# One transformer block: forget-gate and latent attention, then gated feed-forward

A Trainium2 kernel in raw Bass for eight cores, and a series of changes to it. Each change is traced through the code, then its result is given.

The kernel normalises eight 512-token tiles, projects them to forget-gate keys, values and queries and to compressed latents, and parks these in DRAM scratch tensors such as `KTF`, `VF` and `KVN`. Later phases read the scratch back, build the latent heads, run attention and a gated feed-forward. Work is cut into small closures (`u_V`, `u_K`, `u_kl` and others) that `weave` interleaves with the next tile's preparation; matmuls rotate through seven PSUM banks with `nbank`, and `held` keeps latent banks out of the rotation. Every instruction is recorded by `P.op` with keys that it reads and writes, from which semaphore waits are made. SBUF bytes are reused through `A.at`, which gives a new buffer the recorded accesses of every buffer that it overlaps.

## The inputs

The reference program's inputs, by name, type and shape, before any split over the cores:

~~~text
x: float32 [4, 4096, 2048]
positions: int32 [4, 4096]
g_attn_norm: float32 [1, 2048]
w_in: float32 [1, 2048, 3912]
b_forget: float32 [1, 8]
g_q_lat: float32 [1, 512]
w_uq: float32 [1, 512, 1536]
g_kv_lat: float32 [1, 256]
w_ukv: float32 [1, 256, 2048]
g_out_mla: float32 [1, 1024]
g_out_fox: float32 [1, 1024]
w_out: float32 [1, 2048, 2048]
g_ffn_norm: float32 [1, 2048]
w_gate: float32 [1, 2048, 5632]
w_up: float32 [1, 2048, 5632]
w_down: float32 [1, 5632, 2048]
g_final_norm: float32 [2048]
~~~

## The kernel

This version passes the check below. Parts that the changes do not touch are left out, as marked.

~~~python
import contextlib
import math
import numpy as np
import concourse.bass as bass
import concourse.mybir as mybir
from concourse.bass_utils import run_bass_kernel_spmd
F32 = mybir.dt.float32
BF16 = mybir.dt.bfloat16
I32 = mybir.dt.int32
U8 = mybir.dt.uint8
AF = mybir.ActivationFunctionType
ALU = mybir.AluOpType
AX = mybir.AxisListType
D = 2048
S = 4096
NB = 32
NO = 16
FF = 5632
NCH = FF // 128
EPS = 1e-6
QSCALE = 1.0 / math.sqrt(192.0)
FSCALE = 1.0 / math.sqrt(128.0)
PI = float(np.pi)
NEG = -1.0e30
ARENA_BYTES = 211968
GROUPED = ("c", "ca", "c2", "c3", "cs", "cq0", "cq1", "pos", "rope", "cb", "cl0", "cl1", "cr0", "cr1", "x0a")
ENGS = ("pe", "act", "dve", "pool", "sp")
class Op:
    __slots__ = ("eng", "fn", "deps", "needed", "count", "dma_sem")
    def __init__(self, eng, fn, dma_sem):
        self.eng = eng
        self.fn = fn
        self.deps = []
        self.needed = False
        self.count = None
        self.dma_sem = dma_sem
def _base(k):
    return k[0] if isinstance(k, tuple) else k
class Prog:
    def __init__(self, nc):
        self.nc = nc
        self.ops = {e: [] for e in ENGS}
        self.state = {}
        self.inherit = {}
        self.touch = {}
        self.last_dma = {}
    def op(self, eng, fn, reads=(), writes=(), dma_sem=None):
        o = Op(eng, fn, dma_sem)
        deps = []
# ... lines 50 to 88 left out
    def emit(self):
# ... lines 90 to 97 left out
        with contextlib.ExitStack() as st:
            sems = {n: st.enter_context(nc.semaphore(n)) for n in all_names}
# ... lines 100 to 138 left out
_DTSZ = {F32: 4, BF16: 2, I32: 4, U8: 1}
class Arena:
    def __init__(self, P, arena_ap):
        self.P = P
        self.a = arena_ap
        self.top = 0
        self.live = []
        self.dead = []
        self.uid = 0
        self.peak = 0
        self.cap = ARENA_BYTES
    def alloc(self, name, shape, dt, parts=128):
        self.uid += 1
        name = "%s#%d" % (name, self.uid)
        n = 1
        for s in shape:
            n *= s
        size = (n * _DTSZ[dt] + 63) // 64 * 64
        off = self.top
        self.top += size
        self.peak = max(self.peak, self.top)
        assert self.top <= self.cap, ("SBUF arena overflow", name, self.top)
        inh = []
        for (nm, o, s) in self.dead:
            if o < off + size and off < o + s:
                inh.extend(self.P.touch.get(nm, {}).values())
        self.P.inherit[name] = inh
        self.live.append((name, off, size))
        v = self.a[0:parts, off:off + n * _DTSZ[dt]].bitcast(dt)
        if len(shape) == 2:
            v = v.rearrange("p (a b) -> p a b", a=shape[0])
        elif len(shape) == 3:
            v = v.rearrange("p (a b c) -> p a b c", a=shape[0], b=shape[1])
        return name, v
    def at(self, name, shape, dt, off):
        self.uid += 1
        name = "%s#%d" % (name, self.uid)
        n = 1
        for s in shape:
            n *= s
        size = n * _DTSZ[dt]
        assert off % 64 == 0 and off + size <= ARENA_BYTES, (name, off, size)
        inh = []
        for (nm, o, s) in self.dead + self.live:
            if o < off + size and off < o + s:
                inh.extend(self.P.touch.get(nm, {}).values())
        self.P.inherit[name] = inh
        self.dead.append((name, off, size))
        v = self.a[:, off:off + size].bitcast(dt)
        if len(shape) == 2:
            v = v.rearrange("p (a b) -> p a b", a=shape[0])
        elif len(shape) == 3:
            v = v.rearrange("p (a b c) -> p a b c", a=shape[0], b=shape[1])
        return name, v
    def mark(self):
        return (self.top, len(self.live))
    def release(self, mark):
        top, nl = mark
        self.dead.extend(self.live[nl:])
        del self.live[nl:]
        self.top = top
def build_program():
    nc = bass.Bass("TRN2", target_bir_lowering=False)
    def din(name, shape, dt=F32):
        return nc.dram_tensor(name, list(shape), dt, kind="ExternalInput").ap()
# ... lines 204 to 233 left out
    out_d = nc.dram_tensor("out", [S // 2, D], F32, kind="ExternalOutput").ap()
    def scratch(name, shape, dt=BF16):
        return nc.dram_tensor(name, list(shape), dt, kind="Internal").ap()
    KTM = scratch("s_ktm", [8, 128, S])
    KTF = scratch("s_ktf", [8, 128, S])
    VM = scratch("s_vm", [S, 1024])
    VF = scratch("s_vf", [S, 1024])
    QTN = scratch("s_qtn", [8, 128, S // 2])
    QTP = scratch("s_qtp", [8, 64, S // 2])
    QTF = scratch("s_qtf", [8, 128, S // 2])
    OTS = scratch("s_ots", [16, 128, S // 2])
    KPE = scratch("s_kpe", [64, S])
    ROPE = scratch("s_rope", [3, 32, S], F32)
    CB = scratch("s_cb", [3, 8, NB, 128])
    KVN = scratch("s_kvn", [8, 128, 2, 512])
    QNT = scratch("s_qnt", [4, 128, 4, 512])
    X1S = scratch("s_x1", [NO, 128, D], F32)
    H2S = scratch("s_h2", [8, 128, 16, 128])
    with contextlib.ExitStack() as es:
        arena_t = es.enter_context(nc.sbuf_tensor("arena", [128, ARENA_BYTES], U8))
        ps_all = es.enter_context(nc.psum_tensor("bank", [128, 4096], F32))[:]
        banks = [ps_all[:, i * 512:(i + 1) * 512] for i in range(8)]
        P = Prog(nc)
        A = Arena(P, arena_t[:])
        BK = [("ps", i) for i in range(8)]
        def bf_bank(i):
            return banks[i][:].bitcast(BF16).rearrange("p (a b) -> p a b", a=8)
        def dma(q, out, in_, reads, writes, sem):
            return P.op(q, lambda e: e.dma_start(out=out, in_=in_), reads=reads, writes=writes, dma_sem=sem)
        def mm(out, lhsT, rhs, start, stop, reads, writes):
            return P.op("pe", lambda e: e.matmul(out, lhsT=lhsT, rhs=rhs, start=start, stop=stop), reads=reads, writes=writes)
        def tr(out, in_, reads, writes):
            return P.op("pe", lambda e: e.transpose(out=out, in_=in_, identity=identb), reads=list(reads) + [k_identb], writes=writes)
        def act(out, in_, func, reads, writes, bias=None, scale=None, accum=None):
            kw = {}
            if bias is not None:
                kw["bias"] = bias
            if scale is not None:
                kw["scale"] = scale
            if accum is not None:
                kw["accum_out"] = accum
            return P.op("act", lambda e: e.activation(out=out, in_=in_, func=func, **kw), reads=reads, writes=writes)
        def amul(out, in_, c, reads, writes):
            return P.op("act", lambda e: e.mul(out=out, in_=in_, mul=c), reads=reads, writes=writes)
        def tcopy(eng, out, in_, reads, writes):
            if eng == "act":
                return P.op("act", lambda e: e.copy(out=out, in_=in_), reads=reads, writes=writes)
            return P.op(eng, lambda e: e.tensor_copy(out=out, in_=in_), reads=reads, writes=writes)
        def tt(eng, out, in0, in1, op, reads, writes):
            return P.op(eng, lambda e: e.tensor_tensor(out=out, in0=in0, in1=in1, op=op), reads=reads, writes=writes)
        def ts(eng, out, in0, s1, s2, op0, op1, reads, writes):
            if s2 is None:
                return P.op(eng, lambda e: e.tensor_scalar(out=out, in0=in0, scalar1=s1, scalar2=None, op0=op0), reads=reads, writes=writes)
            return P.op(eng, lambda e: e.tensor_scalar(out=out, in0=in0, scalar1=s1, scalar2=s2, op0=op0, op1=op1), reads=reads, writes=writes)
        def stt(eng, out, in0, scalar, in1, op0, op1, reads, writes):
            return P.op(eng, lambda e: e.scalar_tensor_tensor(out=out, in0=in0, scalar=scalar, in1=in1, op0=op0, op1=op1), reads=reads, writes=writes)
        def memset(eng, ap, val, writes):
            return P.op(eng, lambda e: e.memset(ap, val), writes=writes)
        def finish():
            P.emit()
            build_program.peak = A.peak
            return nc
# ... lines 296 to 298 left out
        k_oneb, oneb = A.alloc("oneb", [1], F32)
        k_hpib, hpib = A.alloc("hpib", [1], F32)
        k_rsa, rstd_att = A.alloc("rstd_att", [NO * 2], F32)
        dma("sp", identf, ident_d, [], [k_identf], "c")
        memset("dve", epsb, EPS, [k_epsb])
        memset("dve", oneb, 1.0, [k_oneb])
        memset("dve", hpib, PI / 2, [k_hpib])
        tcopy("dve", identb, identf, [k_identf], [k_identb])
        cnt_sm = [0]
        k_lnv, lnv_all = A.alloc("lnv", [64], F32)
        def rsqrt_mean(ssq_ap, k_ssq, n_feat, out_ap, k_out, width):
            o = cnt_sm[0] % 2
            cnt_sm[0] += 1
            lnv = lnv_all[:, o * 32:o * 32 + width]
            act(lnv, ssq_ap, AF.Ln, [k_ssq, k_epsb], [(k_lnv, o)], bias=epsb, scale=1.0 / n_feat)
            act(out_ap, lnv, AF.Exp, [(k_lnv, o)], [k_out], scale=-0.5)
        attn_mark = A.mark()
        k_onesb, onesb = A.alloc("onesb", [128], BF16)
        k_flog, flog = A.alloc("flog", [NB, 8], F32)
        k_bfg, bfg = A.alloc("bfg", [8], F32)
        k_if, invf = A.alloc("invf", [1], F32)
        k_dlt, dlt = A.alloc("dlt", [2, NO], F32)
        k_gat, gat = A.alloc("gat", [16], F32)
        k_gq, gq = A.alloc("gq", [4], F32)
        k_gkv, gkv = A.alloc("gkv", [2], F32)
        dma("act", gat, g_attn, [], [k_gat], "cg")
        dma("act", bfg, b_fg.partition_broadcast(128), [], [k_bfg], "ca")
        dma("act", invf, invf_d, [], [k_if], "cf")
        dma("act", dlt, dlt_d.rearrange("p (a n) -> p a n", a=2), [], [k_dlt], "ca")
        dma("act", gq, g_q, [], [k_gq], "ca")
        dma("act", gkv, g_kv, [], [k_gkv], "ca")
        memset("dve", onesb, 1.0, [k_onesb])
        NT = 8
# ... lines 332 to 337 left out
        off_ql = A.live[-1][1]
        k_wfq, wfq = A.alloc("wfq", [8, 16, 128], BF16)
        off_fq = A.live[-1][1]
        k_wfk, wfk = A.alloc("wfk", [8, 16, 128], BF16)
        off_fk = A.live[-1][1]
# ... lines 343 to 345 left out
        off_xs = A.live[-1][1]
        k_sq, sq = A.alloc("sq", [2, 4, 512], BF16)
        off_sq = A.live[-1][1]
        k_rbc, rbc = A.alloc("rbc", [2, 512], F32)
        k_rnat, rnat = A.alloc("rnat", [2, 4], F32)
        k_vst, vst = A.alloc("vst", [4, 512], BF16)
        k_kst, kst = A.alloc("kst", [4, 512], BF16)
        k_lst, lst = A.alloc("lst", [4, 512], BF16)
        k_fac, fac = A.alloc("fac", [512], F32)
        k_pst, pst = A.alloc("pst", [512], F32)
        k_cs, cs = A.alloc("cs", [512], F32)
        off_fac = A.live[-3][1]
        def rope_stages():
            tb0 = off_fq
            k_pi, pos_i = A.at("pos_i", [1024], I32, tb0)
            k_pf, pos_f = A.at("pos_f", [1024], F32, tb0 + 4096)
            k_t1, t1 = A.at("t1", [1024], F32, tb0 + 8192)
            k_kk, kk_ = A.at("kk", [1024], F32, tb0 + 12288)
            k_cos, cosT = A.at("cosT", [1024], F32, tb0 + 16384)
            k_sin, sinT = A.at("sinT", [1024], F32, tb0 + 20480)
            for q in range(4):
                dma("sp", pos_i[q * 32:(q + 1) * 32, :], pos_d[q * 1024:(q + 1) * 1024].partition_broadcast(32), [], [(k_pi, q)], "pos")
            MAGIC = 12582912.0
            C1 = 6.28125
            C2 = 2 * PI - 6.28125
            def r0():
                tcopy("dve", pos_f, pos_i, [(k_pi, q) for q in range(4)], [k_pf])
                ts("dve", pos_f, pos_f, invf, None, ALU.mult, None, [k_pf, k_if], [k_pf])
                ts("dve", t1, pos_f, 1.0 / (2 * PI), MAGIC, ALU.mult, ALU.add, [k_pf], [k_t1])
                ts("dve", kk_, t1, -MAGIC, None, ALU.add, None, [k_t1], [k_kk])
            def r1():
                stt("dve", t1, kk_, -C1, pos_f, ALU.mult, ALU.add, [k_kk, k_pf], [k_t1])
                stt("dve", pos_f, kk_, -C2, t1, ALU.mult, ALU.add, [k_kk, k_t1], [k_pf])
                ts("dve", pos_f, pos_f, -3.1415925, 3.1415925, ALU.max, ALU.min, [k_pf], [k_pf])
                stt("dve", t1, pos_f, -1.0, pos_f, ALU.mult, ALU.max, [k_pf], [k_t1])
            def r2():
                act(cosT, t1, AF.Sin, [k_t1, k_hpib], [k_cos], bias=hpib, scale=-1.0)
                ts("dve", kk_, t1, -PI / 2, None, ALU.add, None, [k_t1], [k_kk])
                stt("dve", t1, kk_, -1.0, kk_, ALU.mult, ALU.max, [k_kk], [k_t1])
            def r3():
                act(sinT, t1, AF.Sin, [k_t1, k_hpib], [k_sin], bias=hpib, scale=-1.0)
                act(kk_, pos_f, AF.Sign, [k_pf], [k_kk])
            def r4():
                tt("dve", sinT, sinT, kk_, ALU.mult, [k_sin, k_kk], [k_sin])
                ts("dve", t1, sinT, -1.0, None, ALU.mult, None, [k_sin], [k_t1])
                for ri, (tl, kt) in enumerate(((cosT, k_cos), (sinT, k_sin), (t1, k_t1))):
                    for q in range(4):
                        dma("sp", ROPE[ri][:, q * 1024:(q + 1) * 1024], tl[q * 32:(q + 1) * 32, :], [kt], [("ROPE", ri, q)], "rope")
            return [r0, r1, r2, r3, r4]
        rope_keys = [("ROPE", ri, q) for ri in range(3) for q in range(4)]
        xst = []
        for c in range(4):
            xst.append(A.at("xst%d" % c, [4, 512], F32, off_fq + 8192 * c))
        for c in range(2):
            xst.append((("xs", c), xs[:, c]))
        for c in range(2):
            xst.append(A.at("xst%d" % (4 + c), [4, 512], F32, off_ql + 8192 * c))
        xst[4] = ((k_xs, 0), xs[:, 0])
        xst[5] = ((k_xs, 1), xs[:, 1])
        def x0_load(t):
            for c in range(4):
                k_, t_ = xst[4 * t + c]
                dma("pool", t_, xT[t][:, c * 4:(c + 1) * 4], [], [k_], "xst%d" % (4 * t + c))
# ... lines 409 to 417 left out
        bkc_ = [0]
        held = set()
        def nbank():
            while bkc_[0] % 7 in held:
                bkc_[0] += 1
            b = bkc_[0] % 7
            bkc_[0] += 1
            return b
        def slot_of(t):
            return t if t < 2 else (t - 1) % 2
        def xbuf(t, c):
            if t < 2:
                return xst[4 * t + c]
            r = c % 2
            return (k_xs, r), xs[:, r]
        def prep_load(t, c):
            k_, t_ = xbuf(t, c)
            dma("sp", t_, xT[t][:, c * 4:(c + 1) * 4], [], [k_], "xs%d" % (c % 2))
        def prep_vec(t, c):
            r = c % 2
            s = slot_of(t)
            kx, xv = xbuf(t, c)
            for kk in range(4):
                k = c * 4 + kk
                ts("dve", hT[:, s, k], xv[:, kk], gat[:, k:k + 1], None, ALU.mult, None, [kx, k_gat], [(k_hT, s, k)])
            xf = xv.rearrange("p a b -> p (a b)")
            act(xf, xf, AF.Square, [kx], [kx])
        def prep_add(t, c):
            r = c % 2
            kx, xv = xbuf(t, c)
            x2 = xv.rearrange("p (a b) c -> p a b c", a=2)
            tt("dve", x2[:, 0], x2[:, 0], x2[:, 1], ALU.add, [kx], [kx])
            tt("dve", sq[:, r, 0], xv[:, 0], xv[:, 1], ALU.add, [kx], [(k_sq, r)])
        def prep_pe(t, c):
            r = c % 2
            s = slot_of(t)
            mm(banks[7], onesb, sq[:, r, 0], c == 0, c == 3, [k_onesb, (k_sq, r)], [BK[7]])
            if c == 3:
                act(rbc[:, s], banks[7], AF.Ln, [BK[7], k_epsb], [(k_rbc, s)], bias=epsb, scale=1.0 / D)
                act(rbc[:, s], rbc[:, s], AF.Exp, [(k_rbc, s)], [(k_rbc, s)], scale=-0.5)
        def prep_nat(t):
            s = slot_of(t)
            b = nbank()
            for blk in range(4):
                mm(banks[b][:, blk:blk + 1], rbc[:, s, blk * 128:(blk + 1) * 128], identf[:, 0:1], True, True, [(k_rbc, s), k_identf], [BK[b]])
            tcopy("dve", rnat[:, s], banks[b][:, 0:4], [BK[b]], [(k_rnat, s)])
        def hk(s):
            return [(k_hT, s, k) for k in range(16)]
        sqc = [0]
        def lat_mm(t, w, kws, nch):
            s = slot_of(t)
            bs = []
            for ch in range(nch):
                b = nbank()
                bs.append(b)
                if ch < nch - (nch % 2):
                    held.add(b)
                for k in range(16):
                    mm(banks[b][:, 0:512], w[:, k, ch * 128:(ch + 1) * 128], hT[:, s, k], k == 0, k == 15, [(k_hT, s, k), kws(k)], [BK[b]])
            return bs
        k_zq, zq = k_lst, lst
        def lat_sq(bs):
            for i, b in enumerate(bs):
                act(zq[:, i], banks[b][:, 0:512], AF.Square, [BK[b]], [(k_zq, i)])
        def lat_norm_a(t, bs, feats):
            s = slot_of(t)
            nb = len(bs)
            b = nbank()
            for i in range(nb):
                mm(banks[b][:, 0:512], onesb, zq[:, i], i == 0, i == nb - 1, [k_onesb, (k_zq, i)], [BK[b]])
            tt("dve", fac, banks[b][:, 0:512], rbc[:, s], ALU.mult, [BK[b], (k_rbc, s)], [k_fac])
            tt("dve", fac, fac, rbc[:, s], ALU.mult, [k_fac, (k_rbc, s)], [k_fac])
            act(fac, fac, AF.Ln, [k_fac, k_epsb], [k_fac], bias=epsb, scale=1.0 / feats)
            act(fac, fac, AF.Exp, [k_fac], [k_fac], scale=-0.5)
        def lat_norm_b(t, bs, g, k_g, dst, dtag):
            s = slot_of(t)
            nb = len(bs)
            tt("dve", fac, fac, rbc[:, s], ALU.mult, [k_fac, (k_rbc, s)], [k_fac])
            for i in range(nb):
                stt("dve", lst[:, i], banks[bs[i]][:, 0:512], g[:, i:i + 1], fac, ALU.mult, ALU.mult, [BK[bs[i]], k_g, k_fac], [(k_lst, i)])
            dma("sp", dst, lst[:, 0:nb], [(k_lst, i) for i in range(nb)], [dtag], "lst")
        kc_ = [0]
        def kslot():
            r = kc_[0] % 4
            kc_[0] += 1
            return r
        def u_kl(t):
            cs_load(t)
            bs = lat_mm(t, wkl, lambda k: (k_wkl, k // 4), 3)
            return u_kl2(t, bs)
        def cs_load(t):
            for i, ri in enumerate((0, 0, 2, 1)):
                dma("sp", cs[i * 32:(i + 1) * 32, :], ROPE[ri][:, t * 512:(t + 1) * 512], rope_keys, [(k_cs, i)], "cs")
        def u_kl2(t, bs):
            s = slot_of(t)
            lat_sq(bs[0:2])
            b = bs[2]
            tt("dve", pst[0:64], banks[b][0:64, 0:512], cs[0:64], ALU.mult, [BK[b], (k_cs, 0), (k_cs, 1)], [k_pst])
            tt("dve", fac[0:64], banks[b][64:128, 0:512], cs[64:128], ALU.mult, [BK[b], (k_cs, 2), (k_cs, 3)], [k_fac])
            tt("dve", pst[0:64], pst[0:64], fac[0:64], ALU.add, [k_pst, k_fac], [k_pst])
            r = kslot()
            tt("dve", kst[0:64, r], pst[0:64], rbc[0:64, s], ALU.mult, [k_pst, (k_rbc, s)], [(k_kst, r)])
            dma("sp", KPE[:, t * 512:(t + 1) * 512], kst[0:64, r], [(k_kst, r)], [("KPE", t)], "kst%d" % r)
            return bs
        def u_kln(t, bs):
            lat_norm_a(t, bs[0:2], 256)
        def u_klm(t, bs):
            lat_norm_b(t, bs[0:2], gkv, k_gkv, KVN[t], ("KVN", t))
        def u_ql(t):
            bs = lat_mm(t, wql, lambda k: k_wql, 4)
            lat_sq(bs)
            return bs
        def u_qln(t, bs):
            lat_norm_a(t, bs, 512)
        def u_qlm(t, bs):
            lat_norm_b(t, bs, gq, k_gq, QNT[t // 2], ("QNT", t // 2))
        vc_ = [0]
        def u_V(t, blk, j):
            s = slot_of(t)
            n = t * 4 + blk
            b = nbank()
            for k in range(16):
                mm(banks[b][:, 0:344], hT[:, s, k, blk * 128:(blk + 1) * 128], wvf[:, j, k], k == 0, k == 15, [(k_hT, s, k), (k_wvf, j)], [BK[b]])
            v = vc_[0] % 4
            vc_[0] += 1
            rs = rnat[:, s, blk:blk + 1]
            w = 344 if j < 2 else 336
            if j == 1:
                ts("dve", vst[:, v, 0:w], banks[b][:, 0:w], rs, None, ALU.mult, None, [BK[b], (k_rnat, s)], [(k_vst, v)])
            else:
                act(vst[:, v, 0:w], banks[b][:, 0:w], AF.Identity, [BK[b], (k_rnat, s)], [(k_vst, v)], scale=rs)
            if j == 2:
                ts("dve", flog[:, n, :], banks[b][:, 336:344], rs, None, ALU.mult, None, [BK[b], (k_rnat, s)], [(k_flog, n)])
            dma("sp", VF[n * 128:(n + 1) * 128, j * 344:j * 344 + w], vst[:, v, 0:w], [(k_vst, v)], [("VF", n, j)], "vst%d" % v)
        def u_K(t, h):
            s = slot_of(t)
            b = nbank()
            for k in range(16):
                mm(banks[b][:, 0:512], wfk[:, h, k], hT[:, s, k], k == 0, k == 15, [(k_hT, s, k), (k_wfk, h)], [BK[b]])
            r = kslot()
            tt("dve", kst[:, r], banks[b][:, 0:512], rbc[:, s], ALU.mult, [BK[b], (k_rbc, s)], [(k_kst, r)])
            dma("sp", KTF[h][:, t * 512:(t + 1) * 512], kst[:, r], [(k_kst, r)], [("KTF", h, t)], "kst%d" % r)
        def u_Q(t, h):
            s = slot_of(t)
            g = t // 2
            b = nbank()
            for k in range(16):
                mm(banks[b][:, 0:512], wfq[:, h, k], hT[:, s, k], k == 0, k == 15, [(k_hT, s, k), (k_wfq, h)], [BK[b]])
            r = kslot()
            stt("dve", kst[:, r], banks[b][:, 0:512], FSCALE, rbc[:, s], ALU.mult, ALU.mult, [BK[b], (k_rbc, s)], [(k_kst, r)])
            dma("sp", QTF[h][:, g * 512:(g + 1) * 512], kst[:, r], [(k_kst, r)], [("QTF", h, g)], "kst%d" % r)
        def kq_units(t):
            st = {}
            u = [lambda: st.__setitem__("kl", u_kl(t)), lambda: u_K(t, 0), lambda: u_kln(t, st["kl"])]
            u += [lambda: u_K(t, 1), lambda: u_klm(t, st["kl"]), lambda: u_K(t, 2), lambda: (u_K(t, 3), held.clear())]
            u += [lambda h=h: u_K(t, h) for h in range(4, 8)]
            return u
        def own_units(t):
            st = {}
            u = [lambda: st.__setitem__("ql", u_ql(t)), lambda: u_Q(t, 0), lambda: u_qln(t, st["ql"])]
            u += [lambda: u_Q(t, 1), lambda: u_qlm(t, st["ql"]), lambda: u_Q(t, 2), lambda: (u_Q(t, 3), held.clear())]
            u += [lambda h=h: u_Q(t, h) for h in range(4, 8)]
            return u
        def tile_units(t):
            u = [lambda b=b, j=j: u_V(t, b, j) for b in range(4) for j in range(3)]
            return u + kq_units(t) + (own_units(t) if t % 2 == 0 else [])
        def prep_units(t):
            def both(*fs):
                return lambda: [f(*a) for f, a in fs]
            return [both((prep_load, (t, 0)), (prep_load, (t, 1))),
                    both((prep_vec, (t, 0)),),
                    both((prep_add, (t, 0)), (prep_vec, (t, 1)), (prep_load, (t, 2))),
                    both((prep_add, (t, 1)), (prep_load, (t, 3)), (prep_pe, (t, 0))),
                    both((prep_vec, (t, 2)), (prep_pe, (t, 1))),
                    both((prep_add, (t, 2)), (prep_vec, (t, 3))),
                    both((prep_add, (t, 3)), (prep_pe, (t, 2))),
                    both((prep_pe, (t, 3)),),
                    both((prep_nat, (t,)),)]
        def weave(main, side):
            n, m = len(main), len(side)
            j = 0
            for i, f in enumerate(main):
                while j < m and j * n <= i * m:
                    side[j]()
                    j += 1
                f()
            while j < m:
                side[j]()
                j += 1
        def prep_first(t):
            for c in range(4):
                prep_vec(t, c)
                prep_add(t, c)
                prep_pe(t, c)
            prep_nat(t)
        prep_first(0)
        for b in range(4):
            u_V(0, b, 0)
        prep_first(1)
        rst = rope_stages()
        k_wql, wql = A.at("wql2", [16, 512], BF16, off_ql)
        dma("pool", wql, w_ql, [], [k_wql], "wql")
        vlist = [(1, b, 0) for b in range(4)] + [(t, b, j) for j in range(1, 3) for t in range(2) for b in range(4)]
        for vi, (t, b, j) in enumerate(vlist):
            u_V(t, b, j)
            if vi % 3 == 2 and rst:
                rst.pop(0)()
        k_wfq, wfq = A.at("wfq2", [8, 16, 128], BF16, off_fq)
        for h in range(8):
            dma("pool", wfq[:, h], w_fq[h], [], [(k_wfq, h)], "wfq%d" % h)
        for f in kq_units(0):
            f()
        for f in kq_units(1):
            f()
        weave(own_units(0), prep_units(2))
        for t in range(2, NT - 1):
            weave(tile_units(t), prep_units(t + 1))
        lu = tile_units(NT - 1)
        for f in lu[:17]:
            f()
        o_ = off_xs
        k_trif, trif = A.at("trif", [128], F32, o_)
        k_onesf, onesf = A.at("onesf", [128], F32, o_ + 512)
        dma("pool", trif, tri_d, [], [k_trif], "c2")
        dma("pool", onesf, ones_d, [], [k_onesf], "c2")
        o_ = off_kl
        k_wkn, wkn = A.at("wkn", [2, 1024], BF16, o_)
        k_wkv, wkv = A.at("wkv", [2, 1024], BF16, o_ + 4096)
        k_wuqn, wuqn = A.at("wuqn", [4, 1024], BF16, o_ + 8192)
        k_wuqp, wuqp = A.at("wuqp", [4, 1024], BF16, o_ + 16384)
        k_kvn, kvn = A.at("kvn", [8, 2, 512], BF16, o_ + 24576)
# ... lines 649 to 662 left out
        for t in range(NT):
            dma("pool", kvn[:, t], KVN[t], [("KVN", t)], [(k_kvn, t)], "wfq%d" % t)
        for g in range(4):
            dma("pool", qnt[:, g], QNT[g], [("QNT", g)], [(k_qnt, g)], "qnt%d" % g)
        for sl in range(2):
            memset("dve", Vb[sl][:, :, 128:130], 1.0, [(kV[sl], "ones")])
# ... lines 669 to 688 left out
        dma("pool", maskF, maskF_d.rearrange("p (a b c) -> p a b c", a=2, b=2), [], [k_maskF], "c4")
        dma("sp", maskM, maskM_d.rearrange("p (a b c) -> p a b c", a=2, b=2), [], [k_maskM], "c3")
        flog_keys = [(k_flog, n) for n in range(NB)]
        tt("dve", z, flog, bfg.unsqueeze(1).broadcast_to([128, NB, 8]), ALU.add, flog_keys + [k_bfg], [k_z])
        ts("dve", z, z, -80.0, None, ALU.max, None, [k_z], [k_z])
        act(lpos, z, AF.Exp, [k_z], [k_l], scale=-1.0)
        act(lpos, lpos, AF.Ln, [k_l, k_oneb], [k_l], bias=oneb, scale=1.0)
        def own_v(ap):
            return ap.rearrange("p (g o i) h -> p g o i h", g=4, o=2)[:, :, 0]
        def oth_v(ap):
            return ap.rearrange("p (g o i) h -> p g o i h", g=4, o=2)[:, :, 1]
        def g4(ap):
            return ap.rearrange("p (g i) h -> p g i h", g=4)
        def c_chain1():
            lflat = lpos.rearrange("p n h -> p (n h)")
            bt, bo = nbank(), nbank()
            mm(banks[bt][:, 0:256], trif, lflat, True, True, [k_trif, k_l], [BK[bt]])
            mm(banks[bo][:, 0:256], onesf, lflat, True, True, [k_onesf, k_l], [BK[bo]])
            tcopy("dve", tbc.rearrange("p n h -> p (n h)"), banks[bo][:, 0:256], [BK[bo]], [k_tb])
            tcopy("dve", negc.rearrange("p n h -> p (n h)"), banks[bt][:, 0:256], [BK[bt]], [k_negc])
            tt("dve", g4(psum_), own_v(tbc), oth_v(tbc), ALU.add, [k_tb], [k_ps])
            memset("dve", Sx[:, 0, :], 0.0, [(k_Sx, 0)])
            for a in range(1, NO):
                tt("dve", Sx[:, a, :], Sx[:, a - 1, :], psum_[:, a - 1, :], ALU.add, [(k_Sx, a - 1), k_ps], [(k_Sx, a)])
            sxk = [(k_Sx, a) for a in range(NO)]
            for o, view, oview in ((0, own_v, oth_v), (1, oth_v, own_v)):
                dv = g4(dlt[:, o, :].unsqueeze(2).broadcast_to([128, NO, 8]))
                tt("dve", view(pre), oview(tbc), dv, ALU.mult, [k_tb, k_dlt], [(k_pre, o)])
                tt("dve", view(pre), view(pre), g4(Sx), ALU.add, [(k_pre, o)] + sxk, [(k_pre, o)])
            tt("dve", negc, negc, pre, ALU.add, [k_negc, (k_pre, 0), (k_pre, 1)], [k_negc])
            for g in range(4):
                tt("dve", biasg[:, g], negc, Sx[:, 4 * g:4 * g + 1, :].broadcast_to([128, NB, 8]), ALU.subtract, [k_negc] + sxk, [(k_bg, g)])
                tt("dve", dg[:, :, 8 * g:8 * g + 8], negc[:, 8 * g:8 * g + 8, :].rearrange("p i h -> p h i"),
                   Sx[:, 4 * g:4 * g + 1, :].broadcast_to([128, 8, 8]).rearrange("p i h -> p h i"), ALU.subtract, [k_negc] + sxk, [(k_dg, g)])
            act(wrel.rearrange("p (g i) h -> p g h i", g=4), dg.rearrange("p h (g o i) -> p g h o i", g=4, o=2)[:, :, :, 0], AF.Exp, [(k_dg, g) for g in range(4)], [k_wr], scale=-1.0)
        def c_chain2():
            for j in range(2):
                b = nbank()
                P.op("pe", lambda e, b=b, j=j: e.transpose(out=banks[b][:, 0:128], in_=dg[:, 4 * j:4 * j + 4].rearrange("p h n -> p (h n)"), identity=identf),
                     reads=[(k_dg, g) for g in range(4)] + [k_identf], writes=[BK[b]])
                tcopy("dve", dgT[:, j], banks[b][:, 0:128], [BK[b]], [(k_dgT, j)])
            dk = [(k_dgT, 0), (k_dgT, 1)]
            tcopy("dve", dp[:, 0], dgT, dk, [(k_dp, 0)])
            tt("dve", dr, dgT, dp[:, 0], ALU.subtract, dk + [(k_dp, 0)], [k_dr])
            tcopy("dve", dp[:, 1], dr, [k_dr], [(k_dp, 1)])
            tt("dve", dr, dr, dp[:, 1], ALU.subtract, [k_dr, (k_dp, 1)], [k_dr])
            tcopy("dve", dp[:, 2], dr, [k_dr], [(k_dp, 2)])
            for part in range(3):
                for j in range(2):
                    dma("sp", CB[part][4 * j:4 * j + 4].rearrange("h n t -> (h n) t"), dp[:, part, j], [(k_dp, part)], [("CB", part, j)], "cb")
        c_chain1()
        for f in lu[17:]:
            f()
        c_chain2()
        o_ = off_fk
        k_cl, cl = A.at("cl", [2, S], BF16, o_)
        k_Q1, QT1 = A.at("QT1", [S // 2], BF16, o_ + 16384)
        k_QP, QP = A.at("QP", [2, S // 2], BF16, o_ + 20480)
        k_gout, gout = A.at("gout", [D], F32, o_ + 28672)
        k_PT, PT = A.at("PT", [8, 512], BF16, o_ + 36864)
        k_sq2, osq = A.at("osq", [512], F32, o_ + 45056)
        k_obf, obf = A.at("obf", [2, 4, 128], BF16, o_ + 47104)
        o_ = off_sq
        k_OTh, OTh = A.at("OTh", [2, S // 2], BF16, o_)
# ... lines 753 to 763 left out
        QTs = ((k_Q0, QT0), (k_Q1, QT1))
        dma("sp", gout, g_out.partition_broadcast(128), [], [k_gout], "c12")
        memset("dve", kpeT[64:128, :], 0.0, [(k_kpeT, "z")])
        VM_v = VM.rearrange("(n p) c -> p n c", p=128)
        VF_v = VF.rearrange("(n p) c -> p n c", p=128)
        HORD = list(range(8, 16)) + list(range(8))
        def head_loads(q, hi):
# ... lines 771 to 781 left out
            for i in range(4):
                dma(q, KTb[sl][:, i * 1024:(i + 1) * 1024], KTsrc[h][:, i * 1024:(i + 1) * 1024],
                    [(ktag, h, 2 * i), (ktag, h, 2 * i + 1)], [(kKT[sl], i)], "KT%d_%d%s" % (sl, i, sx))
                dma(q, Vb[sl][:, i * 8:(i + 1) * 8, 0:128], Vsrc[:, i * 8:(i + 1) * 8, h * 128:(h + 1) * 128],
                    [k_ for n in range(i * 8, (i + 1) * 8) for k_ in ([(vtag, n, j) for j in range(3) if j * 344 < (h + 1) * 128 and (j + 1) * 344 > h * 128] if fox else [(vtag, n, h // 4)])], [(kV[sl], i)], "V%d_%d%s" % (sl, i, sx))
        def head_aux(q, hi):
            if hi >= 16:
# ... lines 789 to 811 left out
        def fbank():
            return 3
        QTP_f = QTP.rearrange("h d t -> (h d) t")
        s2c = [0]
        def sslot():
            r = s2c[0] % 4
            s2c[0] += 1
            return r
        def m_qtab(g):
            t = 2 * g
            k_cq, cq = kcq[g % 2], cqb[g % 2]
            for j, rows in enumerate(((0, 0, 0, 0), (2, 1, 2, 1))):
                for i, ri in enumerate(rows):
                    dma("sp", cq[i * 32:(i + 1) * 32, j], ROPE[ri][:, t * 512:(t + 1) * 512], rope_keys, [(k_cq, j, i)], "cq%d" % (g % 2))
        def m_qp(g, c, half):
            k_cq, cq = kcq[g % 2], cqb[g % 2]
            b = fbank()
            o = half * 512
            for k in range(4):
                mm(banks[b][:, 0:512], wuqp[:, k, o + c * 128:o + (c + 1) * 128], qnt[:, g, k], k == 0, k == 3, [k_wuqp, (k_qnt, g)], [BK[b]])
            dst, kd = ((qa, k_qa), (qb, k_qb))[half]
            stt("dve", dst, banks[b][:, 0:512], QSCALE, cq[:, half], ALU.mult, ALU.mult, [BK[b]] + [(k_cq, half, i) for i in range(4)], [kd])
            if half == 1:
                r = sslot()
                tt("dve", stg[:, r], qa, qb, ALU.add, [k_qa, k_qb], [(k_stg, r)])
                dma("sp", QTP_f[c * 128:(c + 1) * 128, g * 512:(g + 1) * 512], stg[:, r], [(k_stg, r)], [("QTP", c, g)], "stg%d" % r)
        def m_qn(g, h):
            b = fbank()
            for k in range(4):
                mm(banks[b][:, 0:512], wuqn[:, k, h * 128:(h + 1) * 128], qnt[:, g, k], k == 0, k == 3, [k_wuqn, (k_qnt, g)], [BK[b]])
            r = sslot()
            ts("dve", stg[:, r], banks[b][:, 0:512], QSCALE, None, ALU.mult, None, [BK[b]], [(k_stg, r)])
            dma("sp", QTN[h][:, g * 512:(g + 1) * 512], stg[:, r], [(k_stg, r)], [("QTN", h, g)], "stg%d" % r)
        def m_kn(t, h):
            b = fbank()
            for k in range(2):
                mm(banks[b][:, 0:512], wkn[:, k, h * 128:(h + 1) * 128], kvn[:, t, k], k == 0, k == 1, [k_wkn, (k_kvn, t)], [BK[b]])
            r = sslot()
            tcopy("dve", stg[:, r], banks[b][:, 0:512], [BK[b]], [(k_stg, r)])
            dma("sp", KTM[h][:, t * 512:(t + 1) * 512], stg[:, r], [(k_stg, r)], [("KTM", h, t)], "stg%d" % r)
        def m_v(t, blk, hf):
# ... lines 853 to 877 left out
        def blk_n(m, ty):
            return (m // 4) * 8 + ty * 4 + m % 4
# ... lines 880 to 947 left out
        def bks(u):
            return [BK[u["slot"] + j] for j in range(len(u["tys"]))]
        def pks(u):
            return [(k_PT, u["pslot"] + j) for j in range(len(u["tys"]))]
        def t_qk(u):
# ... lines 953 to 955 left out
            W = 512 - 128 * u["i"]
# ... lines 957 to 967 left out
        def t_sm(u):
            fox = u["hh"] >= 8
            h = u["hh"] % 8
            W = 512 - 128 * u["i"]
# ... lines 972 to 984 left out
        def nop():
            pass
# ... lines 987 to 1018 left out
            def f1():
                P.op("dve", lambda e, o=rcb[:, gs].unsqueeze(2), i_=osb[:, gs, :, 128:129]: e.reciprocal(out=o, in_=i_), reads=ok, writes=[(k_rcb, gs)])
                tt("dve", of3, osb[:, gs, :, 0:128], rcb[:, gs].unsqueeze(2).broadcast_to([128, 4, 128]), ALU.mult, ok + [(k_rcb, gs)], [k_of])
            def f2():
                tt("dve", obf[:, gs], of3, gout[:, hh * 128:(hh + 1) * 128].unsqueeze(1).broadcast_to([128, 4, 128]), ALU.mult, [k_of, k_gout], [(k_obf, gs)])
            def f3():
                tt("dve", osq, of32, of32, ALU.mult, [k_of], [k_sq2])
            def f4():
                P.op("dve", lambda e, o=ssq_att[:, 4 * g:4 * g + 4, hh]: e.tensor_reduce(out=o, in_=os3, axis=AX.X, op=ALU.add),
                     reads=[k_sq2], writes=[(k_ssa, g, hh)])
            def do_tr():
                for j in range(2):
                    b = ob + j
                    tv = banks[b][:, 320:448].bitcast(BF16).rearrange("p (a d) -> p a d", a=2)
                    for q in range(2):
                        tr(tv[:, q, :], obf[:, gs, 2 * j + q], [(k_obf, gs)], [BK[b]])
                    tcopy("dve", OTh[:, sl, g * 512 + j * 256:g * 512 + (j + 1) * 256], tv.rearrange("p a d -> p (a d)"), [BK[b]], [(k_OTh, sl, g, j)])
                dma("sp", OTS[hh][:, g * 512:(g + 1) * 512], OTh[:, sl, g * 512:(g + 1) * 512], [(k_OTh, sl, g, 0), (k_OTh, sl, g, 1)], [("OTS", hh, g)], "OTh%d_%d" % (sl, g))
# ... lines 1037 to 1042 left out
        def pe_cost(u):
            W = 512 - 128 * u["i"]
            c = 0
            for ty in u["tys"]:
                c += (W / 2.4 + 3) * (1 if u["hh"] >= 8 and not u["dia"] else 2) + (W // 128) * 57
            return c
        def act_cost(u):
            W = 512 - 128 * u["i"]
            return (260 if u["hh"] >= 8 and not u["dia"] else 170) + 0.85 * W * len(u["tys"])
# ... lines 1052 to 1054 left out
        GORD = (3, 0, 2, 1)
# ... lines 1056 to 1070 left out
        def x_load(bi):
            a = GORD[bi // 4] * 4 + bi % 4
            r = bi % 3
            dma("sp", xr[r], x_own[a * 128:(a + 1) * 128, :], [], [(k_xr[r], ct) for ct in range(4)], "xr%d" % r)
# ... lines 1075 to 1086 left out
        U = len(units)
# ... lines 1088 to 1138 left out
        NG = NCH // 4
        def gu_load(c):
            for j, wv in enumerate((w_gate, w_up)):
                sl = 2 * (c % 3) + j
                cc = c % NCH
                dma("pool", wgu[sl], wv[cc], [], [k_w[sl]], "wgu%d" % sl)
# ... lines 1145 to 1208 left out
        def wd_load(c):
            cc = c % NCH
            dma("pool", wd[:, c % 8, :], w_down[cc * 128:(cc + 1) * 128, :], [], [(k_wd, c % 8)], "wd%d" % (c % 8))
# ... lines 1212 to 1233 left out
        def final(tg, i):
            bi = tg * 8 + i
            xk = [(k_x1, i, ct) for ct in range(4)]
            act(sq5, x1[:, i, :], AF.Square, xk, [k_sq5, (k_ss3, bi)], accum=ss3[:, bi:bi + 1])
            rsqrt_mean(ss3[:, bi:bi + 1], (k_ss3, bi), D, rs3[:, bi:bi + 1], (k_rs3, bi), 1)
        def final2(tg, i):
            bi = tg * 8 + i
            a = GORD[bi // 4] * 4 + bi % 4
            xk = [(k_x1, i, ct) for ct in range(4)]
            stt("dve", x1[:, i, :], x1[:, i, :], rs3[:, bi:bi + 1], gfin, ALU.mult, ALU.mult, xk + [(k_rs3, bi), k_gfin], xk)
            dma("sp", out_d[a * 128:(a + 1) * 128, :], x1[:, i, :], xk, [("out", a)], "xo%d" % i)
        def x1_load(tg, after=()):
            for i in range(8):
                dma("sp", x1[:, i, :], X1S[tg * 8 + i], [("X1S", tg * 8 + i)] + list(after), [(k_x1, i, ct) for ct in range(4)], "xo%d" % i)
# ... lines 1248 to 1277 left out
def own_blocks(par):
    r = []
    for j in range(8):
        r += [4 * j, 4 * j + 3] if par == 0 else [4 * j + 1, 4 * j + 2]
    return r
def key_order(par):
    ow, ot = own_blocks(par), own_blocks(1 - par)
    r = []
    for g in range(4):
        r += ow[4 * g:4 * g + 4] + ot[4 * g:4 * g + 4]
    return r
# ... lines 1289 to 1313 left out
_NC_CACHE = {}
def _kmaj(w):
    k = w.shape[0] // 128
    return np.ascontiguousarray(w.reshape(k, 128, w.shape[1]).transpose(1, 0, 2))
def _heads(w):
    return np.ascontiguousarray(w.reshape(16, 128, 8, 128).transpose(2, 1, 0, 3))
def _chunks(w):
    return np.ascontiguousarray(w.reshape(16, 128, NCH, 128).transpose(2, 1, 0, 3))
# ... lines 1322 to 1369 left out
~~~

## The check

Each version is built for the chip and then run in the instruction-level simulator with its race detector on. The run must end, and the outputs must be finite and agree with the reference within bounds. A version can fail by a data race (a PSUM bank conflict among them), a semaphore race, a deadlock, NaN or inf, wrong values, a read of memory that it has not written, or a refusal by the build. The simulator fills memory that was never written with NaN and refuses most reads of bytes that still belong to an earlier tile.

## Change 1, to the kernel above

This one passes the check and is taken as given; a later change starts from it.

~~~diff
--- before.py
+++ after.py
@@ -737,7 +737,7 @@
                 for j in range(2):
                     dma("sp", CB[part][4 * j:4 * j + 4].rearrange("h n t -> (h n) t"), dp[:, part, j], [(k_dp, part)], [("CB", part, j)], "cb")
         c_chain1()
-        for f in lu[17:]:
+        for f in lu[16:]:
             f()
         c_chain2()
         o_ = off_fk
~~~

## Change 2, to the kernel above

~~~diff
--- before.py
+++ after.py
@@ -364,34 +364,28 @@
             k_cos, cosT = A.at("cosT", [1024], F32, tb0 + 16384)
             k_sin, sinT = A.at("sinT", [1024], F32, tb0 + 20480)
             for q in range(4):
-                dma("sp", pos_i[q * 32:(q + 1) * 32, :], pos_d[q * 1024:(q + 1) * 1024].partition_broadcast(32), [], [(k_pi, q)], "pos")
+                dma("act", pos_i[q * 32:(q + 1) * 32, :], pos_d[q * 1024:(q + 1) * 1024].partition_broadcast(32), [], [(k_pi, q)], "pos")
             MAGIC = 12582912.0
             C1 = 6.28125
             C2 = 2 * PI - 6.28125
-            def r0():
-                tcopy("dve", pos_f, pos_i, [(k_pi, q) for q in range(4)], [k_pf])
-                ts("dve", pos_f, pos_f, invf, None, ALU.mult, None, [k_pf, k_if], [k_pf])
-                ts("dve", t1, pos_f, 1.0 / (2 * PI), MAGIC, ALU.mult, ALU.add, [k_pf], [k_t1])
-                ts("dve", kk_, t1, -MAGIC, None, ALU.add, None, [k_t1], [k_kk])
-            def r1():
-                stt("dve", t1, kk_, -C1, pos_f, ALU.mult, ALU.add, [k_kk, k_pf], [k_t1])
-                stt("dve", pos_f, kk_, -C2, t1, ALU.mult, ALU.add, [k_kk, k_t1], [k_pf])
-                ts("dve", pos_f, pos_f, -3.1415925, 3.1415925, ALU.max, ALU.min, [k_pf], [k_pf])
-                stt("dve", t1, pos_f, -1.0, pos_f, ALU.mult, ALU.max, [k_pf], [k_t1])
-            def r2():
-                act(cosT, t1, AF.Sin, [k_t1, k_hpib], [k_cos], bias=hpib, scale=-1.0)
-                ts("dve", kk_, t1, -PI / 2, None, ALU.add, None, [k_t1], [k_kk])
-                stt("dve", t1, kk_, -1.0, kk_, ALU.mult, ALU.max, [k_kk], [k_t1])
-            def r3():
-                act(sinT, t1, AF.Sin, [k_t1, k_hpib], [k_sin], bias=hpib, scale=-1.0)
-                act(kk_, pos_f, AF.Sign, [k_pf], [k_kk])
-            def r4():
-                tt("dve", sinT, sinT, kk_, ALU.mult, [k_sin, k_kk], [k_sin])
-                ts("dve", t1, sinT, -1.0, None, ALU.mult, None, [k_sin], [k_t1])
-                for ri, (tl, kt) in enumerate(((cosT, k_cos), (sinT, k_sin), (t1, k_t1))):
-                    for q in range(4):
-                        dma("sp", ROPE[ri][:, q * 1024:(q + 1) * 1024], tl[q * 32:(q + 1) * 32, :], [kt], [("ROPE", ri, q)], "rope")
-            return [r0, r1, r2, r3, r4]
+            tcopy("dve", pos_f, pos_i, [(k_pi, q) for q in range(4)], [k_pf])
+            ts("dve", pos_f, pos_f, invf, None, ALU.mult, None, [k_pf, k_if], [k_pf])
+            ts("dve", t1, pos_f, 1.0 / (2 * PI), MAGIC, ALU.mult, ALU.add, [k_pf], [k_t1])
+            ts("dve", kk_, t1, -MAGIC, None, ALU.add, None, [k_t1], [k_kk])
+            stt("dve", t1, kk_, -C1, pos_f, ALU.mult, ALU.add, [k_kk, k_pf], [k_t1])
+            stt("dve", pos_f, kk_, -C2, t1, ALU.mult, ALU.add, [k_kk, k_t1], [k_pf])
+            ts("dve", pos_f, pos_f, -3.1415925, 3.1415925, ALU.max, ALU.min, [k_pf], [k_pf])
+            stt("dve", t1, pos_f, -1.0, pos_f, ALU.mult, ALU.max, [k_pf], [k_t1])
+            act(cosT, t1, AF.Sin, [k_t1, k_hpib], [k_cos], bias=hpib, scale=-1.0)
+            ts("dve", kk_, t1, -PI / 2, None, ALU.add, None, [k_t1], [k_kk])
+            stt("dve", t1, kk_, -1.0, kk_, ALU.mult, ALU.max, [k_kk], [k_t1])
+            act(sinT, t1, AF.Sin, [k_t1, k_hpib], [k_sin], bias=hpib, scale=-1.0)
+            act(kk_, pos_f, AF.Sign, [k_pf], [k_kk])
+            tt("dve", sinT, sinT, kk_, ALU.mult, [k_sin, k_kk], [k_sin])
+            ts("dve", t1, sinT, -1.0, None, ALU.mult, None, [k_sin], [k_t1])
+            for ri, (tl, kt) in enumerate(((cosT, k_cos), (sinT, k_sin), (t1, k_t1))):
+                for q in range(4):
+                    dma("act", ROPE[ri][:, q * 1024:(q + 1) * 1024], tl[q * 32:(q + 1) * 32, :], [kt], [("ROPE", ri, q)], "rope")
         rope_keys = [("ROPE", ri, q) for ri in range(3) for q in range(4)]
         xst = []
         for c in range(4):
~~~

The rope stages become straight-line code emitted when `rope_stages()` is called, and the `pos` and `rope` DMAs move from the `sp` queue to the `act` queue. Two things are to be checked: whether the `ROPE` store of `cosT` waits for the completion of the activation that writes it on the same engine, and whether the `pos_i` loads wait for every access to the `xst` tiles at `off_fq`.

`act(cosT, t1, AF.Sin, [k_t1, k_hpib], [k_cos], ...)` writes `cosT`, and its four stores list `[kt]`, here `k_cos`, so they name that activation as their producer. A second chain orders the pair too. `stt("dve", t1, kk_, -1.0, kk_, ...)` rewrites `t1`, which the activation reads, so it waits for the activation to complete; `act(sinT, t1, ...)` reads the new `t1` and stands ahead of the stores in the `act` list. The final `sinT` and the negated `t1` come from the vector engine, so their eight stores wait across engines.

`pos_i` takes 4096 bytes at `off_fq`, inside the 8192 bytes of `xst0`. The call follows `prep_first(0)`, whose multiplies, in-place Square and adds on `xst0` are already recorded, so `A.at` copies their `touch` entries into `inherit` for `pos_i`. The adds run on the vector engine and read what the Square wrote, so the loads wait for all of them on either queue.

The function now returns None, so the test `vi % 3 == 2 and rst` pops nothing. All twelve `ROPE` stores are recorded before `A.at("wfq2", ...)` reuses the bytes and before `cs_load` reads the tables.

Verdict: it passes the check.

Result: the version passed the check.

## Change 3, on top of change 2

~~~diff
--- before.py
+++ after.py
@@ -355,7 +355,7 @@
         k_pst, pst = A.alloc("pst", [512], F32)
         k_cs, cs = A.alloc("cs", [512], F32)
         off_fac = A.live[-3][1]
-        def rope_stages():
+        def rope_tables():
             tb0 = off_fq
             k_pi, pos_i = A.at("pos_i", [1024], I32, tb0)
             k_pf, pos_f = A.at("pos_f", [1024], F32, tb0 + 4096)
@@ -436,9 +436,6 @@
                 ts("dve", hT[:, s, k], xv[:, kk], gat[:, k:k + 1], None, ALU.mult, None, [kx, k_gat], [(k_hT, s, k)])
             xf = xv.rearrange("p a b -> p (a b)")
             act(xf, xf, AF.Square, [kx], [kx])
-        def prep_add(t, c):
-            r = c % 2
-            kx, xv = xbuf(t, c)
             x2 = xv.rearrange("p (a b) c -> p a b c", a=2)
             tt("dve", x2[:, 0], x2[:, 0], x2[:, 1], ALU.add, [kx], [kx])
             tt("dve", sq[:, r, 0], xv[:, 0], xv[:, 1], ALU.add, [kx], [(k_sq, r)])
@@ -473,7 +470,7 @@
         def lat_sq(bs):
             for i, b in enumerate(bs):
                 act(zq[:, i], banks[b][:, 0:512], AF.Square, [BK[b]], [(k_zq, i)])
-        def lat_norm_a(t, bs, feats):
+        def lat_norm(t, bs, g, k_g, feats, dst, dtag):
             s = slot_of(t)
             nb = len(bs)
             b = nbank()
@@ -483,9 +480,6 @@
             tt("dve", fac, fac, rbc[:, s], ALU.mult, [k_fac, (k_rbc, s)], [k_fac])
             act(fac, fac, AF.Ln, [k_fac, k_epsb], [k_fac], bias=epsb, scale=1.0 / feats)
             act(fac, fac, AF.Exp, [k_fac], [k_fac], scale=-0.5)
-        def lat_norm_b(t, bs, g, k_g, dst, dtag):
-            s = slot_of(t)
-            nb = len(bs)
             tt("dve", fac, fac, rbc[:, s], ALU.mult, [k_fac, (k_rbc, s)], [k_fac])
             for i in range(nb):
                 stt("dve", lst[:, i], banks[bs[i]][:, 0:512], g[:, i:i + 1], fac, ALU.mult, ALU.mult, [BK[bs[i]], k_g, k_fac], [(k_lst, i)])
@@ -514,17 +508,13 @@
             dma("sp", KPE[:, t * 512:(t + 1) * 512], kst[0:64, r], [(k_kst, r)], [("KPE", t)], "kst%d" % r)
             return bs
         def u_kln(t, bs):
-            lat_norm_a(t, bs[0:2], 256)
-        def u_klm(t, bs):
-            lat_norm_b(t, bs[0:2], gkv, k_gkv, KVN[t], ("KVN", t))
+            lat_norm(t, bs[0:2], gkv, k_gkv, 256, KVN[t], ("KVN", t))
         def u_ql(t):
             bs = lat_mm(t, wql, lambda k: k_wql, 4)
             lat_sq(bs)
             return bs
         def u_qln(t, bs):
-            lat_norm_a(t, bs, 512)
-        def u_qlm(t, bs):
-            lat_norm_b(t, bs, gq, k_gq, QNT[t // 2], ("QNT", t // 2))
+            lat_norm(t, bs, gq, k_gq, 512, QNT[t // 2], ("QNT", t // 2))
         vc_ = [0]
         def u_V(t, blk, j):
             s = slot_of(t)
@@ -563,14 +553,14 @@
         def kq_units(t):
             st = {}
             u = [lambda: st.__setitem__("kl", u_kl(t)), lambda: u_K(t, 0), lambda: u_kln(t, st["kl"])]
-            u += [lambda: u_K(t, 1), lambda: u_klm(t, st["kl"]), lambda: u_K(t, 2), lambda: (u_K(t, 3), held.clear())]
-            u += [lambda h=h: u_K(t, h) for h in range(4, 8)]
+            u += [lambda: u_K(t, 1), lambda: (u_K(t, 2), held.clear())]
+            u += [lambda h=h: u_K(t, h) for h in range(3, 8)]
             return u
         def own_units(t):
             st = {}
             u = [lambda: st.__setitem__("ql", u_ql(t)), lambda: u_Q(t, 0), lambda: u_qln(t, st["ql"])]
-            u += [lambda: u_Q(t, 1), lambda: u_qlm(t, st["ql"]), lambda: u_Q(t, 2), lambda: (u_Q(t, 3), held.clear())]
-            u += [lambda h=h: u_Q(t, h) for h in range(4, 8)]
+            u += [lambda: u_Q(t, 1), lambda: (u_Q(t, 2), held.clear())]
+            u += [lambda h=h: u_Q(t, h) for h in range(3, 8)]
             return u
         def tile_units(t):
             u = [lambda b=b, j=j: u_V(t, b, j) for b in range(4) for j in range(3)]
@@ -579,12 +569,10 @@
             def both(*fs):
                 return lambda: [f(*a) for f, a in fs]
             return [both((prep_load, (t, 0)), (prep_load, (t, 1))),
-                    both((prep_vec, (t, 0)),),
-                    both((prep_add, (t, 0)), (prep_vec, (t, 1)), (prep_load, (t, 2))),
-                    both((prep_add, (t, 1)), (prep_load, (t, 3)), (prep_pe, (t, 0))),
+                    both((prep_vec, (t, 0)), (prep_load, (t, 2))),
+                    both((prep_vec, (t, 1)), (prep_load, (t, 3)), (prep_pe, (t, 0))),
                     both((prep_vec, (t, 2)), (prep_pe, (t, 1))),
-                    both((prep_add, (t, 2)), (prep_vec, (t, 3))),
-                    both((prep_add, (t, 3)), (prep_pe, (t, 2))),
+                    both((prep_vec, (t, 3)), (prep_pe, (t, 2))),
                     both((prep_pe, (t, 3)),),
                     both((prep_nat, (t,)),)]
         def weave(main, side):
@@ -601,24 +589,24 @@
         def prep_first(t):
             for c in range(4):
                 prep_vec(t, c)
-                prep_add(t, c)
                 prep_pe(t, c)
             prep_nat(t)
         prep_first(0)
         for b in range(4):
             u_V(0, b, 0)
         prep_first(1)
-        rst = rope_stages()
+        rope_tables()
         k_wql, wql = A.at("wql2", [16, 512], BF16, off_ql)
+        k_wfq, wfq = A.at("wfq2", [8, 16, 128], BF16, off_fq)
         dma("pool", wql, w_ql, [], [k_wql], "wql")
-        vlist = [(1, b, 0) for b in range(4)] + [(t, b, j) for j in range(1, 3) for t in range(2) for b in range(4)]
-        for vi, (t, b, j) in enumerate(vlist):
-            u_V(t, b, j)
-            if vi % 3 == 2 and rst:
-                rst.pop(0)()
-        k_wfq, wfq = A.at("wfq2", [8, 16, 128], BF16, off_fq)
         for h in range(8):
             dma("pool", wfq[:, h], w_fq[h], [], [(k_wfq, h)], "wfq%d" % h)
+        for b in range(4):
+            u_V(1, b, 0)
+        for j in range(1, 3):
+            for t in range(2):
+                for b in range(4):
+                    u_V(t, b, j)
         for f in kq_units(0):
             f()
         for f in kq_units(1):
@@ -627,7 +615,7 @@
         for t in range(2, NT - 1):
             weave(tile_units(t), prep_units(t + 1))
         lu = tile_units(NT - 1)
-        for f in lu[:17]:
+        for f in lu[:16]:
             f()
         o_ = off_xs
         k_trif, trif = A.at("trif", [128], F32, o_)
@@ -731,7 +719,7 @@
                 for j in range(2):
                     dma("sp", CB[part][4 * j:4 * j + 4].rearrange("h n t -> (h n) t"), dp[:, part, j], [(k_dp, part)], [("CB", part, j)], "cb")
         c_chain1()
-        for f in lu[17:]:
+        for f in lu[16:]:
             f()
         c_chain2()
         o_ = off_fk
~~~

The split helpers are merged into `prep_vec` and `lat_norm`, `rope_stages` is renamed `rope_tables`, the `wfq` loads move ahead of the remaining `u_V` units of tiles 0 and 1, and `lu` is cut at 16. Two things are to be checked: whether the `wfq2` loads wait for the rope buffers' last accesses at `off_fq`, and whether `lu[:16]` contains the unit that stores `KVN[7]` before `kvn` loads it.

`wfq2` spans 8·16·128·2 = 32768 bytes from `off_fq`. The six rope buffers fill the first 24576 of them, and `xst0` to `xst3` the whole span. `rope_tables()` is straight-line code, so its twelve `ROPE` stores are recorded when `A.at("wfq2", ...)` runs and gathers the `touch` entries of every overlapped buffer. The eight `pool` loads therefore wait for the last reads of `cosT`, `sinT` and `t1`.

The merged `prep_vec` keeps the order of its slots: `prep_vec(t, 2)` rewrites `sq[:, 0, 0]` one unit after `prep_pe(t, 0)`, and `prep_load(t, 2)` follows the adds of chunk 0.

`tile_units(7)` gives twelve `u_V` units at 0 to 11, then `u_kl` at 12, `u_K(7, 0)` at 13, `u_kln` at 14 and `u_K(7, 1)` at 15. `u_kln` now calls `lat_norm`, which ends with the DMA of `lst` to `KVN[7]` under the tag `("KVN", 7)`. That writer lies inside `lu[:16]`, so the later `pool` load of `kvn[:, 7]`, which reads the tag, waits for it. Only `u_K(7, 2)` to `u_K(7, 7)` remain.

Verdict: it passes the check.

Result: the version passed the check.

## Change 4, on top of change 3

~~~diff
--- before.py
+++ after.py
@@ -364,7 +364,7 @@
             k_cos, cosT = A.at("cosT", [1024], F32, tb0 + 16384)
             k_sin, sinT = A.at("sinT", [1024], F32, tb0 + 20480)
             for q in range(4):
-                dma("act", pos_i[q * 32:(q + 1) * 32, :], pos_d[q * 1024:(q + 1) * 1024].partition_broadcast(32), [], [(k_pi, q)], "pos")
+                dma("sp", pos_i[q * 32:(q + 1) * 32, :], pos_d[q * 1024:(q + 1) * 1024].partition_broadcast(32), [], [(k_pi, q)], "pos")
             MAGIC = 12582912.0
             C1 = 6.28125
             C2 = 2 * PI - 6.28125
~~~

The four `pos_i` loads in `rope_tables` move from the `act` queue to the `sp` queue, and the `ROPE` stores stay on `act`. Two things are to be checked: whether the `sp` loads wait for all earlier accesses to the `xst` bytes at `off_fq`, and whether the copy into `pos_f` waits on `pos` for all four loads.

`pos_i` lies at `off_fq` and takes the first 4096 bytes of `xst0`. The accesses to `xst0` are its load, the four multiplies of `prep_vec(0, 0)`, the in-place Square and the two adds; `prep_first(0)` has recorded all of its part before `rope_tables()` is called. `A.at("pos_i", ...)` copies the overlapped buffer's `touch` entries into `inherit` under the new name. This attaches to the name, not to a queue, so the `sp` loads wait for the same accesses as loads on `act` would.

The four loads write `(k_pi, 0)` to `(k_pi, 3)`, 32 partitions each, together 128. `tcopy("dve", pos_f, pos_i, ...)` lists all four keys. The Trainium skill's DMA page says that only a DMA's full 16 increments show its data landed, and that when two DMAs in flight share one semaphore, a wait for the earlier one's count can pass before its data has landed, because the later one's increments can fill the count. Here the copy depends on every load issued on `pos`, 4·16 = 64 increments, so none can stand in for another.

The `ROPE` stores use their own semaphore, `rope`, still raised from `act` alone. Nothing rewrites `pos_i` before `wfq2`, which inherits the copy.

Verdict: it passes the check.

Result: the version passed the check.

## Change 5, on top of change 1

~~~diff
--- before.py
+++ after.py
@@ -633,7 +633,7 @@
         for t in range(2, NT - 1):
             weave(tile_units(t), prep_units(t + 1))
         lu = tile_units(NT - 1)
-        for f in lu[:17]:
+        for f in lu[:16]:
             f()
         o_ = off_xs
         k_trif, trif = A.at("trif", [128], F32, o_)
~~~

The first loop over the last tile's units now stops at `lu[:16]`, so `u_klm` is emitted once, after `c_chain1()`. Two things are to be checked: whether `fac`, `lst` and the held banks are still intact when `u_klm` uses them there, and whether the store to `KVN[7]` precedes the DMA that loads it into `kvn`.

`tile_units(7)` lists twelve `u_V` units, then `u_kl` at index 12, `u_K(7, 0)`, `u_kln` at 14, `u_K(7, 1)` and `u_klm` at 16. The first loop now ends after index 15. The two latent banks stay in `held` until `held.clear()` in unit 18, so `nbank` in `c_chain1` skips them, and no printed line between the loops lists `k_fac` or `k_lst`. No break shows here.

`KVN[7]` has one writer, the `dma("sp", dst, ...)` that ends `lat_norm_b`, reached with `KVN[7]` only through `u_klm`; `u_kln` stops at the Exp into `fac`. Between the two loops stands `dma("pool", kvn[:, t], KVN[t], [("KVN", t)], ...)` for all eight tiles. `P.op` builds `deps` when it is called, so the loads of tiles 0 to 6 find their stores recorded, while tile 7 finds none.

The store is recorded afterwards and writes a key that the load has read, so it is ordered behind the load. `KVN` is Internal scratch that nothing else fills. The load fetches all of `KVN[7]` unwritten, which is NaN in the simulator, and `kvn[:, 7]` is what `m_kn(7, h)` multiplies.

Verdict: it produces NaN or inf.

Result: the version produced NaN or inf.

~~~text
NonfiniteError: s_kvn has 131072 nan elements, 100%
~~~
